# A change to a kernel

A Trainium2 kernel in raw Bass. Each change is traced through the code before it is run; then its result is given, and at the end why.

## The inputs

From the reference program:

~~~python
D_MODEL = 2048
BATCH = 1
SEQ = 256
DEPTH = 1
N_MEM = 256
NORM_EPS = 1e-6
SSD_WIDTH = D_MODEL // 2
SSD_HEAD_DIM = 64
SSD_HEADS = SSD_WIDTH // SSD_HEAD_DIM
SSD_GROUPS = 2
SSD_HEADS_PER_GROUP = SSD_HEADS // SSD_GROUPS
SSD_STATE = 128
SSD_CONV = 4
SSD_CHUNK = 128
SSD_CONV_DIM = SSD_WIDTH + 2 * SSD_GROUPS * SSD_STATE
SSD_IN = SSD_WIDTH + SSD_CONV_DIM + SSD_HEADS
RWKV_WIDTH = D_MODEL - SSD_WIDTH
RWKV_HEAD_DIM = 64
RWKV_HEADS = RWKV_WIDTH // RWKV_HEAD_DIM
RWKV_DECAY_RANK = 96
RWKV_AAA_RANK = 96
RWKV_GATE_RANK = 256
RWKV_IN = 3 * RWKV_WIDTH + RWKV_DECAY_RANK + RWKV_AAA_RANK + RWKV_GATE_RANK
RWKV_LN_EPS = 64e-5
MIX_WIDTH = SSD_WIDTH + RWKV_WIDTH
D_IN = SSD_IN + RWKV_IN
XATTN_HEADS = 4
XATTN_HEAD_DIM = D_MODEL // XATTN_HEADS
D_FF = 4 * D_MODEL
GRID_W = 64
CTX_LEN = 256
D_MIX = D_MODEL
HEAD_DIM = 128
NA_WIDTH = D_MIX // 2
NA_HEADS = NA_WIDTH // HEAD_DIM
NA_KH = 8
NA_KW = 16
FN_WIDTH = D_MIX // 4
FN_GROUPS = 4
HY_ORDER = 2
HY_BANDS = 16
def setup_inputs(seed=0):
    out = dict(first_inputs(seed))
    for name, value in second_inputs(seed + 1).items():
        if name != "x":
            out[name + "_2"] = value
    return out
def setup_inputs(seed=0):
    import zlib
    import numpy as np
    out = dict(_drawn_inputs(seed))
    spreads = {}
    factors = {'norm_mix_g': 2.709,
     'ssd_conv_b': 6.753,
     'ssd_norm_g': 4.999,
     'rwkv_w2': 7.308,
     'rwkv_a0': 4.184,
     'rwkv_k_k': 4.581,
     'rwkv_k_a': 3.123,
     'rwkv_ln_w': 8.0,
     'rwkv_ln_b': 8.0,
     'norm_x_g': 8.0,
     'norm_mem_g': 8.0,
     'norm_ffn_g': 3.398,
     'final_norm_g': 2.852,
     'norm1_g_2': 8.0,
     'norm2_g_2': 21.844,
     'na_rpb_2': 64.0,
     'hy_conv_b_2': 40.078,
     'hy_b1_2': 7.274,
     'hy_b2_2': 8.0,
     'hy_freq_2': 8.0,
     'hy_bias_2': 8.0,
     'mix_norm_g_2': 35.392,
     'ffn_conv_b_2': 24.304,
     'final_norm_g_2': 20.679}
    for name, (base, spread) in spreads.items():
        noise = np.random.default_rng([zlib.crc32(name.encode()), seed]).standard_normal(out[name].shape)
        drawn = base * np.exp(spread * noise) if base else spread * noise
        out[name] = jnp.asarray(drawn.astype(out[name].dtype))
    for name, factor in factors.items():
        out[name] = (out[name] * factor).astype(out[name].dtype)
    return out
~~~

## The kernel

This version passes the check below. Parts that the changes do not touch are left out, as marked.

~~~python
from contextlib import ExitStack
from itertools import accumulate, islice
import concourse.bass as bass
from concourse import mybir
F32 = mybir.dt.float32
F32R = mybir.dt.float32r
ACT = mybir.ActivationFunctionType
ALU = mybir.AluOpType
AX_X = mybir.AxisListType.X
ADD, SUB, MUL, MAX, MIN = ALU.add, ALU.subtract, ALU.mult, ALU.max, ALU.min
P = 128
T = 256
NR = 10
# ... lines 14 to 20 left out
WC = 4
# ... lines 22 to 26 left out
CN = 512
# ... lines 28 to 38 left out
    out, at = {}, 0
# ... lines 40 to 43 left out
class Count:
    def __init__(self, sem, by):
        self.sem, self.by, self.n, self.points, self.total = sem, by, 0, {}, 0
    def up(self, *points):
        self.n += self.by
        for point in points:
            self.points[point] = self.n
        return self.sem, self.by
    def at(self, *point):
        return self.sem, self.points.get(point[0] if len(point) == 1 else point, self.by)
    def now(self):
        return self.sem, self.n
    def end(self):
        return self.sem, max(self.total, self.by)
# ... lines 58 to 78 left out
        self.parts, self.seen, self.due = list(parts), set(), 0.0
# ... lines 80 to 90 left out
    def beside(self, product, every=1.0):
        for weight in product:
            self.due = min(self.due, 0.0) + every * (1.0 if weight is None else weight)
            while self.due > 0 and self.parts:
                self.due -= self.step()
# ... lines 96 to 110 left out
    for _ in range(n):
# ... lines 112 to 116 left out
    for _ in range(n):
        yield next(steps)
def weave(main, extra, per, times=1):
    n = 0
    for weight in main:
        yield weight
        n += 1
        if n % per == 0:
            for other in islice(extra, times):
                yield other
# ... lines 127 to 135 left out
def build(nc, A_, out):
    top = ExitStack()
    with top:
        counts = []
        def count(name, by=1):
            counts.append(Count(top.enter_context(nc.semaphore("s_" + name)), by))
# ... lines 142 to 144 left out
        def scope(side="left"):
# ... lines 146 to 159 left out
        SF = new("sf", [P, 31, 2])
# ... lines 161 to 163 left out
        HX = new("h1", [P, 16, 2 * T], F32R)
        HH, HL = HX[:, :, 0:T], HX[:, :, T:2 * T]
# ... lines 166 to 177 left out
        DT = new("dt", [16, 4, T])
        RS1 = new("rs1", [P, T])
# ... lines 180 to 194 left out
        rk, new = scope("right")
        RK = new("rk", [P, 28, T + 1])
# ... lines 197 to 259 left out
        CH = new("chi", [P, 16, T], F32R)
        CL = new("clo", [P, 16, T], F32R)
# ... lines 262 to 313 left out
        def col(name, j=0, rows=P):
            return PK[0:rows, off[name] + j:off[name] + j + 1]
        def cols_of(name, j, n):
            return PK[:, off[name] + j:off[name] + j + n]
        w_in = [landing(f"chunk{i}") for i in range(NR)]
# ... lines 319 to 322 left out
        res, xat, ctx, ff1, sn = (Stage(count, n) for n in ("res", "xattn", "ctx", "ffn1", "norm2"))
        inn, nat, hyn, fou, mgd, ff2 = (Stage(count, n) for n in ("inner", "na", "hyena", "fourier", "merged", "ffn2"))
        d_pk, d_mt, d_m1, d_sel = (landing(n) for n in ("pk", "mt", "m1", "sel"))
        d_x0 = [landing(f"x0_{g}") for g in range(4)]
        d_h1, d_h3, d_df0, d_spec, d_mem, d_w2, d_g2 = (landing(n) for n in ("h1", "h3", "df0", "spec", "mem", "w2", "g2"))
        d_stg = [landing(f"stg{i}") for i in range(4)]
        d_xt, d_kx, d_cx, d_ms, d_df, d_fc, d_sp, d_out = (landing(n) for n in ("xt", "kx", "cx", "ms", "df", "fc", "sp", "out"))
# ... lines 330 to 338 stand in the diff
                ck = min(CS // group[0][1], 4)
                ids = [[] for _ in group]
                for (c0, n), mine in zip(group, ids):
                    PL[name].append((len(blocks_made), c0, n, mine))
                    blocks_made.append(by)
                for k in range(0, kt, ck):
                    m = min(ck, kt - k)
                    for (c0, n), mine in zip(group, ids):
                        mine.append(chunk(w, k0, k, m, c0, n))
                        yield
        def in_order(blocks):
            return sorted((i, bi, ci, g, n, k0, m, ids) for bi, (g, c0, n, ids) in enumerate(blocks)
                          for ci, (i, k0, m) in enumerate(ids))
        def cols(a, b, step=CN):
            return [(c, min(step, b - c)) for c in range(a, b, step)]
        def plan_ada(name, a, b):
            PL[name] = []
            for n in range(a, b):
                PL[name].append((n, []))
                for k in range(0, 16, 2):
                    PL[name][-1][1].append(chunk("ada_w_2", 0, k, 2, 512 * n, 512))
                    plain.add(len(chunks) - 1)
                    if n >= NA0:
                        summed[len(chunks) - 1] = n, k // 2, PL[name][-1][1]
                    yield
        def made(steps):
# ... lines 365 to 372 stand in the diff
        made(woven)
        made(plan("out", "w_out", 0, 16, cols(0, 2048, 256), "v", 2))
        made(plan("xq", "xattn_wq", 0, 16, cols(0, 2048, 256), "v"))
        made(plan("xo", "xattn_wo", 0, 16, cols(0, 2048, 256), "v", 2))
        woven = plan_ada("ada2", NA0, 22)
        for i in range(4):
            made(weave(plan(f"up{i}", "ffn_w1", 0, 16, cols(2048 * i, 2048 * i + 2048, 256), "v"), woven if i else iter(()), WF))
            made(weave(plan(f"dn{i}", "ffn_w2", 16 * i, 16, cols(0, 2048, 256), "v"), woven, WF))
        woven = plan_ada("ada3", 22, 24)
        for name, c in (("k2c", 1024), ("v2c", 2048), ("k2x", 1024), ("v2x", 2048)):
            made(weave(plan(name, "w_in_2", 0, 16, cols(c, c + 1024, 512 if name[0] == "v" else 256), "a"), woven, WC))
        made(plan("q2", "w_in_2", 0, 16, cols(0, 1024), "a"))
        made(plan("fh", "w_in_2", 0, 16, cols(3072, 5120), "a"))
        made(plan("outa", "w_out_2", 0, 8, cols(0, 2048, 256), "v"))
        made(plan("outb", "w_out_2", 8, 8, cols(0, 2048, 256), "v", 2))
        for i in range(4):
            made(plan(f"ga{i}", "ffn_w_up_2", 0, 16, cols(1408 * i, 1408 * i + 1408, 256), "v", 1 if i else 2))
            made(plan(f"uu{i}", "ffn_w_up_2", 0, 16, cols(5632 + 1408 * i, 5632 + 1408 * i + 1408, 256), "v"))
            made(plan(f"dd{i}", "ffn_w_down_2", 11 * i, 11, cols(0, 2048, 256), "v"))
        halved = [i for i in range(len(chunks)) if i not in plain]
        nth = {i: n for n, i in enumerate(halved)}
        upto = list(accumulate(i not in plain for i in range(len(chunks))))
        def reach(i, ahead):
            return min(halved[min(upto[i] - 1 + ahead, len(halved) - 1)], i + NR - 4 + ahead)
        def view(t, i):
# ... lines 398 to 404 stand in the diff
            return view(WHI[nth[i] % NH], i)
        def raw(i):
            return view(WRAW[i % NR], i)
        def low(i):
            return view(WLO[i % NR], i)
        def product_done(e, name):
            e.wait_ge(*mm.at("chunk", final(name)))
        def tile_of(g, q):
            return PSUM[:, 2 * (g % 2) + q // 2, (q % 2) * T:(q % 2) * T + T]
        def banks_free(e, g):
            if g < 2:
                return
            if blocks_made[g - 2] == "a":
# ... lines 418 to 420 left out
        def last_ends(e, name):
            for g, _, _, _ in PL[name][-2:]:
                e.wait_ge(*(ev_a if blocks_made[g] == "a" else ev_v).at("blk", g))
        def split_hi(e, i):
            if i not in plain:
# ... lines 426 to 428 left out
                e.activation(high(i), raw(i), ACT.Copy).then_inc(*hi.up(i))
        def split_lo(e, i):
            if i in summed:
                rows_v(e, *summed[i])
            if i not in plain:
                e.wait_ge(*hi.at(i))
                e.tensor_tensor(low(i), raw(i), high(i).bitcast(F32), SUB).then_inc(*lo.up(i))
        def no_split(e, i):
            pass
        def stream(e, split, ahead, blocks, evac=None, post=None, carry=None, per=1, last=None):
            done = []
            t = 0
            for i, bi, ci, g, n, k0, m, ids in in_order(blocks):
                split(e, reach(i, ahead))
                if bi == 0 and carry:
                    carry(e, ci)
                if last and bi == len(blocks) - 1:
                    last(e, ci)
                if post and done:
# ... lines 448 to 462 stand in the diff
                        need(e, k0 + m - 1)
                    if k0 == 0:
                        banks_free(e, g)
                    nt = len(at) * len(pairs)
                    w_hi, w_lo = high(i), low(i)
# ... lines 468 to 481 stand in the diff
                                if ends:
                                    x.then_inc(*mm.up(*ends))
                    if bi == 0 and carry:
                        carry(e, ci)
                    yield
        def gemm_wide_p(e, blocks, X, need, carry=None, each_k=False):
            for i, bi, ci, g, n, k0, m, ids in in_order(blocks):
                e.wait_ge(*lo.at(i))
                singly = each_k and bi == 0 and k0 == 0
                if bi == 0 and not singly:
                    need(e, k0 + m - 1)
                if k0 == 0:
                    banks_free(e, g)
                w_hi, w_lo = high(i), low(i)
                nt = n // 128
                for j, kk in [(j, kk) for kk in range(m) for j in range(nt)] if singly else [(j, kk) for j in range(nt) for kk in range(m)]:
                    s, k = 128 * j, k0 + kk
                    if singly and j == 0:
                        need(e, k)
                    last = i == ids[-1][0] and kk == m - 1
                    e.matmul(both_of(g, j), w_hi[:, kk, s:s + 128], X[:, k, :], start=k == 0, stop=False, skip_group_check=True)
                    x = e.matmul(first_of(g, j), w_lo[:, kk, s:s + 128], X[:, k, 0:T], start=False, stop=last, skip_group_check=True)
                    ends = [("tile", g, j)] if last else []
                    if j == nt - 1 and kk == m - 1:
                        ends.append(("chunk", i))
                    if ends:
                        x.then_inc(*mm.up(*ends))
                if bi == 0 and carry:
                    carry(e, ci)
# ... lines 511 to 517 left out
        def gemm_tok_p(e, blocks, lhs, need):
            for bi, (g, c0, n, ids) in enumerate(blocks):
                for i, k0, m in ids:
                    e.wait_ge(*lo.at(i))
                    if bi == 0:
                        need(e, k0 + m - 1)
                    if k0 == 0:
                        banks_free(e, g)
                    w_hi, w_lo = high(i), low(i)
                    for r, (XH, XL, sl) in enumerate(lhs):
                        o = tok_tile(g, r, n)
                        for kk in range(m):
                            k = k0 + kk
                            last = i == ids[-1][0] and kk == m - 1
                            e.matmul(o, XH[:, k, sl], w_hi[:, kk, 0:n], start=k == 0 and r * n % 512 == 0, stop=False,
                                     skip_group_check=True)
                            e.matmul(o, XL[:, k, sl], w_hi[:, kk, 0:n], start=False, stop=False, skip_group_check=True)
                            x = e.matmul(o, XH[:, k, sl], w_lo[:, kk, 0:n], start=False, stop=last, skip_group_check=True)
                            per = 512 // n
                            ends = [("tile", g, t) for t in range(r - r % per, r + 1)] if last and r % per == per - 1 else []
                            if kk == m - 1 and r == len(lhs) - 1:
                                ends.append(("chunk", i))
# ... lines 540 to 544 left out
        def tok_stream(e, split, ahead, blocks, nr, evac=None, last=None):
            for bi, (g, c0, n, ids) in enumerate(blocks):
                for ci, (i, k0, m) in enumerate(ids):
                    split(e, reach(i, ahead))
                    if last and bi == len(blocks) - 1:
                        last(e, ci)
# ... lines 551 to 556 left out
        def ada_first_a(e):
            for g in range(4):
                e.dma_start(X0[:, 4 * g:4 * g + 4, :], A_["x"][:, 4 * g:4 * g + 4, :]).then_inc(*d_x0[g].up("all"))
            e.dma_start(MT[:, :], A_["mats"]).then_inc(*d_mt.up("all"))
# ... lines 561 to 569 left out
        def ada_p(e, name, mo, weight=None):
# ... lines 571 to 575 left out
            for n, ids in PL[name]:
                for ci, (i, k0, m) in enumerate(ids):
# ... lines 578 to 584 left out
                    if ci % 2:
# ... lines 586 to 591 left out
                        x.then_inc(*mm.up(*(ends + [("ada", n)] if k0 == 14 else ends)))
# ... lines 593 to 621 left out
        def rows_v(e, n, ci, ids):
# ... lines 623 to 626 left out
            if ci:
                e.wait_ge(*ada.v.at("sum", before))
            for kk in range(2):
                w, by = raw(i)[:, kk, :], SF[:, k0 + kk, 0:1]
# ... lines 631 to 634 left out
            x.then_inc(*ada.v.up(("sum", i)))
# ... lines 636 to 665 left out
        def norm_a(e, s, src, tmp, rs, n_eps, H, gain=None, shift=None, need=None):
# ... lines 667 to 670 left out
            for g in range(1, 4):
                if g > 1:
                    e.wait_ge(*s.g.at("sum", g - 1))
# ... lines 674 to 695 left out
        def norm_g(e, s, tmp):
            yield
            for g in range(1, 4):
# ... lines 699 to 702 left out
                e.tensor_tensor(tmp[:, 0:4, :], tmp[:, 0:4, :], tmp[:, 4:8, :], ADD).then_inc(*s.g.up(("sum", g)))
# ... lines 704 to 711 left out
        def norm_p(e, s, tmp, need=None):
# ... lines 713 to 716 left out
            e.wait_ge(*s.g.at("sum", 3))
# ... lines 718 to 765 left out
        def sums_a(e, s, src, tmp, rs, rc=None, weight=None):
            e.activation(tmp[:, 0:4, :], src[:, 0:4, :], ACT.Square).then_inc(*s.a.up(("sq", 0)))
            yield weight
            for g in range(1, 4):
                if g > 1:
                    e.wait_ge(*s.g.at("sum", g - 1))
# ... lines 772 to 780 left out
        def sums_g(e, s, tmp):
            for g in range(1, 4):
# ... lines 783 to 785 left out
                e.tensor_tensor(tmp[:, 0:4, :], tmp[:, 0:4, :], tmp[:, 4:8, :], ADD).then_inc(*s.g.up(("sum", g)))
        def sums_p(e, s, tmp, column=False, weight=None):
            yield from idle(7, weight)
            e.wait_ge(*s.g.at("sum", 3))
# ... lines 790 to 817 left out
        def mem_high(e, g):
            e.wait_ge(*mm.at("chunk", PL["in_rwkv"][-1][3][g][0]))
# ... lines 820 to 827 left out
        def load_filters(e):
            e.dma_start(ZT[:, :], A_["zt"]).then_inc(*d_h1.up())
            e.dma_start(FW1[:, :], A_["hy_w1"]).then_inc(*d_h1.up())
            e.dma_start(FW2[:, :], A_["hy_w2"]).then_inc(*d_h1.up("all"))
            e.dma_start(FW3[:, :], A_["hy_w3"]).then_inc(*d_h3.up())
            e.dma_start(WN[:, :, :, :].rearrange("p a b t -> p (a b t)"), A_["win"]).then_inc(*d_h3.up("all"))
            e.dma_start(DF0[:, :, :, :].rearrange("p a b t -> p (a b t)"), A_["dft"][:, 0:1024]).then_inc(*d_df0.up("all"))
# ... lines 835 to 876 left out
        def spectrum_v(e):
            d = [HD[:, i, :] for i in range(3)]
            yield
            for layer, bias in enumerate(("hy_b1", "hy_b2")):
                e.wait_ge(*spt.p.at("layer", layer))
                e.tensor_scalar(d[0], PSUM[0:64, 6 + layer, 0:T], col(bias, rows=64), col("hy_freq", rows=64), ADD,
# ... lines 883 to 926 left out
        def ssd_evac_v(e, g, q, t, what):
            e.wait_ge(*mm.at("tile", g, q))
            if t == 0:
                e.wait_ge(*fn.v.at("rs"))
            ps = tile_of(g, q)
            if t < 8:
                x = e.tensor_tensor(ZZ[:, t, :], ps, RS1[:, :], MUL)
# ... lines 934 to 940 stand in the diff
                e.wait_ge(*ev_v.at("ssd", t))
                e.activation(ZZ[:, t, :], ZZ[:, t, :], ACT.Silu).then_inc(*ssd.a.up(("gate", t)))
        def rwkv_evac_v(e, g, q, t, what):
# ... lines 944 to 949 stand in the diff
            e.wait_ge(*ev_v.at("ssd", 20))
            e.wait_ge(*fills.at("xpad"))
            for n, j in enumerate(CONV):
                b = AC[:, j % 2, :]
                if n > 1:
                    e.wait_ge(*ssd.a.at("xs", n - 2))
# ... lines 956 to 960 left out
            d = [DT[0:16, i, :] for i in range(4)]
            e.tensor_scalar(d[0], d[0], col("dt_bias", rows=16), None, ADD).then_inc(*ssd.v.up())
# ... lines 963 to 1047 left out
        def ssd_a(e):
# ... lines 1049 to 1058 left out
            e.activation(d[1], d[1], ACT.Ln, bias=col("one", rows=16)).then_inc(*ssd.a.up("ln"))
# ... lines 1060 to 1189 left out
        def row(j):
            return (j + 2) % 28
        def UU(a, b):
            return RK[:, row(a):row(a) + b - a, 1:T + 1]
        def U(j):
            return RK[:, row(j), 1:T + 1]
# ... lines 1196 to 1222 left out
        def load_w2(e, hf):
            c = slice(512 * hf, 512 * hf + 512)
            e.dma_start(BT[0:96, 0, :], A_["rw2"][:, c]).then_inc(*d_w2.up())
            e.dma_start(KT[0:96, 0, :], A_["ra2"][:, c]).then_inc(*d_w2.up(("half", hf)))
        def mixing_g(e):
            e.tensor_tensor(M1C[:, 1:10, 0:64], M1C[:, 1:10, 0:64], M1C[:, 1:10, 64:128], ADD).then_inc(*rw.g.up())
            e.tensor_tensor(M1C[:, 0, 0:64], ident[:, 0:64], ident[:, 64:128], ADD).then_inc(*rw.g.up("masks"))
            for n in range(14):
# ... lines 1231 to 1233 left out
                e.tensor_tensor(RING[n % 3], RK[:, row(2 * n):row(2 * n) + 2, 0:T], UU(2 * n, 2 * n + 2), SUB).then_inc(*rw.g.up(("shift", n)))
        def half_g(e, hf):
            c0, p0 = 512 * hf, 4 * hf
# ... lines 1237 to 1248 left out
            e.tensor_tensor(rr, rr, kq, MUL).then_inc(*rw.g.up(("rk", hf)))
            yield
            yield 0.5
            e.wait_ge(*rw.v.at("kk", hf))
# ... lines 1253 to 1266 left out
            e.dma_start(G2, A_["rg2"].rearrange("(k p) n -> p k n", p=P)[:, :, c0:c0 + 512]).then_inc(*d_g2.up(("half", hf)))
# ... lines 1268 to 1273 left out
            if hf:
                e.wait_ge(*rw.p.at("s3", 1))
                e.dma_start(XT[:, :, :], A_["x"]).then_inc(*d_xt.up("all"))
# ... lines 1277 to 1307 left out
        def half_v(e, hf):
# ... lines 1309 to 1340 left out
            e.tensor_tensor(KK[:, :, :], KK[:, :, :], two(4), MUL).then_inc(*rw.v.up(("kk", hf)))
# ... lines 1342 to 1353 left out
            pairs = [Pair(hf, 0), Pair(hf, 1)]
# ... lines 1355 to 1381 left out
        def pair_v(e, hf, tq):
# ... lines 1383 to 1399 left out
            e.wait_ge(rw.v.sem, rw.v.n - 1)
# ... lines 1401 to 1425 left out
        def half_a(e, hf):
# ... lines 1427 to 1441 left out
            x.then_inc(*rw.a.up(("kk", hf)))
# ... lines 1443 to 1534 left out
        def half_p(e, hf):
# ... lines 1536 to 1569 left out
            pairs = [Pair(hf, 0), Pair(hf, 1)]
# ... lines 1571 to 1739 left out
        def xk_evac_v(e, g, q, t, what):
# ... lines 1741 to 1743 left out
            e.tensor_tensor(stage(t), tile_of(g, q), RS2, MUL).then_inc(*ev_v.up((what, g), ("kx", t)))
# ... lines 1745 to 1756 left out
        def mix_a(e, g):
# ... lines 1758 to 1760 left out
            e.activation(HH[:, 4 * g:4 * g + 4, :], mixed_of(g), ACT.Copy).then_inc(*mx.a.up(("hi", g)))
        def mix_v(e, g):
            e.wait_ge(*mx.a.at("hi", g))
            e.tensor_tensor(HL[:, 4 * g:4 * g + 4, :], mixed_of(g), HH[:, 4 * g:4 * g + 4, :].bitcast(F32), SUB).then_inc(*mx.v.up(("lo", g)))
# ... lines 1765 to 1774 left out
        def first_part_v(e, g, q, t, what):
            e.wait_ge(*mm.at("tile", g, q))
            e.scalar_tensor_tensor(XT[:, t, :], tile_of(g, q), MOD[:, 32 + t, 0:1], XT[:, t, :], MUL, ADD).then_inc(*ev_v.up((what, g)))
# ... lines 1778 to 1845 left out
        def xhead_v(e, hd):
# ... lines 1847 to 1863 left out
            for d in range(4):
                dt = 4 * hd + d
                e.wait_ge(*xat.a.at("oh", dt))
                e.tensor_tensor(HL[:, dt, :], PSUM[:, 6 + d % 2, 0:T], HH[:, dt, :].bitcast(F32), SUB).then_inc(*xat.v.up(("o", dt)))
                yield
        def xhead_a(e, hd):
# ... lines 1870 to 1888 left out
            for d in range(4):
                dt = 4 * hd + d
                e.wait_ge(*xat.p.at("pv", dt))
                e.activation(HH[:, dt, :], PSUM[:, 6 + d % 2, 0:T], ACT.Copy).then_inc(*xat.a.up(("oh", dt)))
# ... lines 1893 to 1910 left out
            e.scalar_tensor_tensor(r, r, 0.0, RS[:, 0, :], MAX, MUL).then_inc(*ev_v.up(("up", i, t)))
# ... lines 1912 to 1920 left out
        def up_post_a(e, i, t):
# ... lines 1922 to 1927 left out
            e.activation(HH[:, t, :], r, ACT.Copy).then_inc(*ff1.a.up(("hi", i, t)))
        def up_post_v(e, i, t):
            e.wait_ge(*ff1.a.at("hi", i, t))
            e.tensor_tensor(HL[:, t, :], RB[:, t % 4, :], HH[:, t, :].bitcast(F32), SUB).then_inc(*ff1.v.up(("lo", i, t)))
# ... lines 1932 to 1980 left out
        def k2_evac_a(e, half, g, q, t, what):
            e.wait_ge(*mm.at("tile", g, q))
            e.activation(K2[:, t, T * half:T * half + T], tile_of(g, q), ACT.Copy).then_inc(*ev_a.up((what, g), ("k2", half)))
# ... lines 1984 to 1986 left out
        def q2_evac_a(e, g, q, t, what):
            e.wait_ge(*mm.at("tile", g, q))
            e.activation(QT2[:, t, :], tile_of(g, q), ACT.Copy).then_inc(*ev_a.up((what, g), ("q2", t)))
        def fh_evac_a(e, g, q, t, what):
            e.wait_ge(*mm.at("tile", g, q))
            if t == 4:
                e.wait_ge(*fills.at("hpad"))
            e.activation(FT[:, t, :] if t < 4 else HY[:, t - 4, 1:T + 1], tile_of(g, q), ACT.Copy).then_inc(*ev_a.up((what, g), ("fh", t)))
        def na_g(e, h):
            if h == 0:
                product_done(e, "v2x")
                e.dma_start(MS[:, :, :].rearrange("p a t -> p (a t)"), A_["namask"]).then_inc(*d_ms.up("all"))
            if h > 1:
                e.wait_ge(*nat.v.at("s", 2 * (h - 2) + 1))
            e.dma_start(BI[:, h % 2, :, :], A_["bias"][h].rearrange("(a p) t -> p a t", p=P)).then_inc(*d_bi[h % 2].up(("head", h)))
# ... lines 2002 to 2341 left out
        def gate_evac_a(e, i, g, q, t, what):
# ... lines 2343 to 2345 left out
            if before is None:
                e.wait_ge(*fills.at("gpad"))
# ... lines 2348 to 2402 left out
            e.wait_ge(*ff2.a.at("hi", gt))
            e.tensor_tensor(FL[:, t, :], UB[:, t % 4, :], FH[:, t, :].bitcast(F32), SUB).then_inc(*ff2.v.up(("lo", gt)))
        def sync(e):
            e.dma_start(PK[:, :], A_["pack"]).then_inc(*d_pk.up("all"))
            for i in range(len(chunks)):
                j = i - NR
                if j in summed:
# ... lines 2410 to 2416 stand in the diff
            e.wait_ge(*d_out.end())
        def tensor(e):
            side = Side(then(lambda e: e.wait_ge(*d_mt.at("all")), e), sums_p(e, fn, TM1, False, 0.3), idle(1), spectrum_p(e))
            side.beside(gemm_p(e, PL["in_ssd"], [(HH, HL)], lambda e, k: e.wait_ge(*fn.v.at("lo", k // 4))), RSPEC)
# ... lines 2421 to 2427 stand in the diff
            extra = ada_p(e, "ada1", MO0[:, :], WA)
            side.beside(weave(gemm_p(e, PL["xk"], [(HH, HL)], lambda e, k: e.wait_ge(*mem.v.at("lo", k // 4))), extra, WK, 2), RW)
            side.beside(weave(gemm_tok_p(e, PL["xv"], [(HH, HL, slice(0, 128)), (HH, HL, slice(128, 256))], lambda e, k: None),
                              extra, WV, 2), RW)
            made(extra)
            e.wait_ge(*ada.v.at("mod", NA0 - 1))
# ... lines 2434 to 2440 left out
            for b in range(4):
                side.beside(gemm_wide_p(e, PL["xq"][2 * b:2 * b + 2], GX, lambda e, k: None if b else e.wait_ge(*res.v.at("lo", "out", k)),
                                        (lambda e, ci: ci == 3 and factor_p(e, "out", ACC[:, :])) if b == 0 else None), 1.4)
                side.parts.append(xhead_p(e, b))
            side.beside(gemm_wide_p(e, PL["xo"][0:2], HX, lambda e, k: e.wait_ge(*xat.v.at("o", 4 * (k // 4) + 3))), 2.0)
            side.rest()
            for _ in gemm_wide_p(e, PL["xo"][2:], HX, lambda e, k: None):
# ... lines 2448 to 2450 left out
            for i in range(4):
# ... lines 2452 to 2454 left out
                side.beside(weave(gemm_wide_p(e, PL[f"up{i}"], GX, lambda e, k: None if i else e.wait_ge(*res.v.at("lo", "xo", k)),
                                              (lambda e, ci: ci == 3 and factor_p(e, "xo", ACC[:, :])) if i == 0 else None),
                                  here, WF))
                side.beside(weave(gemm_wide_p(e, PL[f"dn{i}"], HX, lambda e, k: e.wait_ge(*ff1.v.at("lo", i, k))),
                                  extra, WF))
            made(extra)
            side.rest()
            def inner_sums(e, ci):
                if ci == 1:
                    factor_p(e, "dn3", ACC[:, :])
                    factor_p(e, "dn3", AC2[:, :], 5, "acc2")
            def ctx_ready(e, k):
# ... lines 2467 to 2473 stand in the diff
            made(extra)
            side = Side(idle(2), then(lambda e: gather_p(e, 23, ACM), e))
            for b in range(2):
                side.beside(gemm_p(e, PL["q2"][b:b + 1], [(GH, GL)], lambda e, k: None), RNA)
                if b == 0:
                    side.parts.append(na_p(e))
            side.parts.append(group_p(e, 0, 8, 1024, 7))
            side.beside(gemm_p(e, PL["fh"][:3], [(GH, GL)], lambda e, k: None), RNA)
            side.rest()
            made(gemm_p(e, PL["fh"][3:], [(GH, GL)], lambda e, k: None))
# ... lines 2484 to 2490 left out
            side.beside(gemm_p(e, PL["outa"], [(GH, GL)], lambda e, k: e.wait_ge(*mgd.v.at("lo", 4 * (k // 4)))), RHY)
# ... lines 2492 to 2498 left out
            for i in range(4):
                for _ in gemm_wide_p(e, PL[f"ga{i}"], GX, lambda e, k: None if i else e.wait_ge(*(sn.v.at("lo1", k) if k < 4 else sn.v.at("lo", k // 4))),
                                     None, i == 0):
                    pass
                for _ in gemm_wide_p(e, PL[f"uu{i}"], GX, lambda e, k: None):
                    pass
                for _ in gemm_wide_p(e, PL[f"dd{i}"], FX, lambda e, k: e.wait_ge(*ff2.v.at("lo", 11 * i + k))):
                    pass
            factor_p(e, "dd3", ACA[:, :])
        def vector(e):
# ... lines 2509 to 2512 left out
            side = Side(then(ada_first_v, e), sums_v(e, fn, RS1[:, :], None, 0.3), then(fn.ended, e), spectrum_v(e))
            side.beside(stream(e, lo_to, 2, PL["in_ssd"], ssd_evac_v, None, lambda e, ci: ci < 2 and x_low(e, 2 + ci)), RSPEC)
# ... lines 2515 to 2517 left out
            side.beside(stream(e, lo_to, 2, PL["in_rwkv"], rwkv_evac_v, last=lambda e, ci: ci and mem_low(e, ci - 1)), 1.25)
# ... lines 2519 to 2524 left out
            side.beside(weave(stream(e, lo_to, 2, PL["xk"], xk_evac_v), extra, WK, 2), RW)
            side.beside(weave(tok_stream(e, lo_to, 2, PL["xv"], 2, last=lambda e, ci: ci and mix_v(e, ci - 1)), extra, WV, 2), RW)
# ... lines 2527 to 2541 left out
            for b in range(4):
                side.beside(stream(e, lo_to, 2, PL["xq"][2 * b:2 * b + 2], lambda e, g, q, t, what: q_evac_v(e, g, q, 4 * b + t, what),
                                   None, out_carry if b == 0 else None), 1.4)
                side.parts.append(xhead_v(e, b))
# ... lines 2546 to 2551 left out
            for _ in stream(e, lo_to, 2, PL["xo"][2:], lambda e, g, q, t, what: add_v(e, "xo", g, q, 4 + t, what),
# ... lines 2553 to 2559 left out
            side = Side(idle(6), norm_v(e, ctx, CX, TM, RS[:, 1, :], CH, CL, lambda j: GS[:, 0, j:j + 1],
# ... lines 2561 to 2625 left out
        def scalar(e):
# ... lines 2627 to 2668 left out
            for _ in stream(e, hi_to, 3, PL["xo"][2:], None, lambda e, t: next_a(e, "xo", 4 + t, "norm_ffn_g"),
# ... lines 2670 to 2676 left out
            side = Side(idle(6), norm_a(e, ctx, CX, TM, RS[:, 1, :], "eps6", CH, lambda j: GS[:, 0, j:j + 1],
                                        lambda j: MOD[:, j, 1:2], lambda e: e.wait_ge(*d_cx.at("all"))))
            extra = mod_a(e, "ada2", hi_to, WA)
            for i in range(4):
# ... lines 2681 to 2684 left out
                side.beside(weave(stream(e, hi_to, 3, PL[f"up{i}"], lambda e, g, q, t, what: up_evac_a(e, i, g, q, t, what),
                                         lambda e, t: up_post_a(e, i, t), xo_carry if i == 0 else None),
                                  here, WF))
                side.beside(weave(stream(e, hi_to, 3, PL[f"dn{i}"], None, (lambda e, t: both_squares_a(e, t)) if i == 3 else None,
# ... lines 2689 to 2697 left out
            side.beside(weave(stream(e, hi_to, 3, PL["k2c"], lambda e, g, q, t, what: k2_evac_a(e, 1, g, q, t, what)), extra, WC))
            side.beside(weave(tok_stream(e, hi_to, 3, PL["v2c"], 2, lambda e, *tile: v2_evac_a(e, 1, *tile)), extra, WC))
            side.rest()
            inn.ended(e)
            made(weave(stream(e, hi_to, 3, PL["k2x"], lambda e, g, q, t, what: k2_evac_a(e, 0, g, q, t, what)), extra, WC))
            made(weave(tok_stream(e, hi_to, 3, PL["v2x"], 2, lambda e, *tile: v2_evac_a(e, 0, *tile)), extra, WC))
            made(extra)
            side = Side()
            for b in range(2):
                side.beside(stream(e, hi_to, 3, PL["q2"][b:b + 1], lambda e, g, q, t, what: q2_evac_a(e, g, q, 4 * b + t, what)), RNA)
                if b == 0:
                    side.parts.append(na_a(e))
            side.parts.append(group_a(e, 0, 8, 1024, 7))
# ... lines 2711 to 2713 left out
            side.beside(stream(e, hi_to, 3, PL["fh"][3:], lambda e, g, q, t, what: fh_evac_a(e, g, q, 12 + t, what),
                               last=lambda e, ci: ci in (3, 5) and merged_high(e, 2 * ci - 6)))
# ... lines 2716 to 2735 left out
            for i in range(4):
                for _ in stream(e, hi_to, 3, PL[f"ga{i}"], lambda e, g, q, t, what: gate_evac_a(e, i, g, q, t, what),
                                lambda e, t: gate_post_a(e, i, t)):
                    pass
                for _ in stream(e, hi_to, 3, PL[f"uu{i}"], lambda e, g, q, t, what: uu_evac_a(e, i, g, q, t, what), lambda e, t: uu_post_a(e, i, t),
                                lambda e, ci: ci < 1 and gate_post_a(e, i, 10)):
                    pass
                for _ in stream(e, hi_to, 3, PL[f"dd{i}"], None,
# ... lines 2744 to 2749 left out
        def gpsimd(e):
            ada_first_g(e)
            e.wait_ge(*d_x0[3].at("all"))
            load_filters(e)
            sums_g(e, fn, TM1)
            fn.ended(e)
            spectrum_g(e)
            spt.ended(e)
            e.wait_ge(*d_spec.at("all"))
            e.memset(XB[:, :, 0:3], 0.0).then_inc(*fills.up("xpad"))
            e.memset(RK[:, :, 0:1], 0.0).then_inc(*fills.up("zpad"))
            e.dma_start(M1[:, :], A_["mats1"]).then_inc(*d_m1.up("all"))
            e.dma_start(SEL[:, :], A_["sel"]).then_inc(*d_sel.up("all"))
            e.wait_ge(*ssd.p.at("yd", 1))
            e.dma_start(MX[:, :, :], A_["mem"]).then_inc(*d_mem.up("all"))
            ssd.ended(e)
            load_w2(e, 0)
            sums_g(e, mem, TM2)
            mixing_g(e)
# ... lines 2769 to 2783 left out
            e.dma_start(CX[:, :, :], A_["ctx"]).then_inc(*d_cx.up("all"))
            for _ in norm_g(e, ctx, TM):
# ... lines 2786 to 2789 left out
            e.memset(HY[:, :, 0:1], 0.0).then_inc(*fills.up())
            e.memset(HY[:, :, T + 1:T + 2], 0.0).then_inc(*fills.up("hpad"))
            for h in range(8):
                for _ in na_g(e, h):
                    pass
            nat.ended(e)
            e.dma_start(DF[:, :, :, :].rearrange("p a b t -> p (a b t)"), A_["dft"]).then_inc(*d_df.up("all"))
            e.dma_start(FC[:, :], A_["fft"]).then_inc(*d_fc.up("all"))
            load_spec(e, 0)
            for _ in hyena_g(e):
# ... lines 2800 to 2803 left out
            e.memset(GP[:, :, 0:1], 0.0).then_inc(*fills.up())
            e.memset(GP[:, :, T + 1:T + 2], 0.0).then_inc(*fills.up("gpad"))
# ... lines 2806 to 2813 left out
        with nc.Block() as block:
            @block.sync
            def _(e):
                sync(e)
            @block.tensor
            def _(e):
                tensor(e)
            @block.vector
            def _(e):
                vector(e)
            @block.scalar
            def _(e):
                scalar(e)
            @block.gpsimd
            def _(e):
                gpsimd(e)
def _layout(inp):
# ... lines 2831 to 2833 left out
    def cols(v, n=None):
        v = np.asarray(v).reshape(-1)
        return np.ascontiguousarray(v.reshape(-1, 128).T)
# ... lines 2837 to 2841 left out
    def tiles(v):
        return np.concatenate([cols(r) for r in v], axis=1)
    mu = a["rwkv_mu"][0]
    mu = np.concatenate([cols(mu[:3072]), padded(mu[3072:3168]), padded(mu[3168:3264]), cols(mu[3264:])], axis=1)
    one = np.ones((128, 1), f)
    parts = {
        "norm_mix_g": cols(a["norm_mix_g"]), "conv_w": tiles(a["ssd_conv_w"][0, :, 0]), "conv_b": cols(a["ssd_conv_b"]),
        "ssd_g": cols(a["ssd_norm_g"]), "ssd_d": cols(np.repeat(a["ssd_d"][0], 64)), "dt_bias": padded(a["ssd_dt_bias"]),
        "a_log": padded(a["ssd_a_log"]), "mu": mu, "w0": cols(a["rwkv_w0"]), "a0": cols(a["rwkv_a0"]),
        "k_k": cols(a["rwkv_k_k"]), "k_a": cols(a["rwkv_k_a"]), "r_k": cols(a["rwkv_r_k"]), "ln_w": cols(a["rwkv_ln_w"]),
# ... lines 2852 to 2903 left out
    row, cc = t // 64, t % 64
# ... lines 2905 to 2928 left out
~~~

## The check

Each version is built for the chip and then run in the instruction-level simulator with its race detector on. The run must end, and the outputs must be finite and agree with the reference within bounds. A version can fail by a data race, a semaphore race, a deadlock, NaN or inf, wrong values, a read of memory that it has not written, or a refusal by the build. The simulator fills memory that was never written with NaN and refuses most reads of bytes that still belong to an earlier tile.

## Change 1, to the kernel above

~~~diff
--- before.py
+++ after.py
@@ -330,9 +330,20 @@
         d_bi = [landing("bi0"), landing("bi1")]
         fills = count("fills")
         chunks, blocks_made, plain, summed = [], [], set(), {}
+        def rows_of(w, k, m, c0, n):
+            return A_[w][k * P:(k + m) * P, c0:c0 + n].rearrange("(k p) n -> p k n", p=P)
         def chunk(w, k0, k, m, c0, n):
-            chunks.append((A_[w][(k0 + k) * P:(k0 + k + m) * P, c0:c0 + n].rearrange("(k p) n -> p k n", p=P), m, n))
+            chunks.append(([(0, n, rows_of(w, k0 + k, m, c0, n))], m, n))
             return len(chunks) - 1, k, m
+        def plan_gathered(name, w, parts, by):
+            n = sum(width for _, width in parts)
+            at = [sum(width for _, width in parts[:j]) for j in range(len(parts))]
+            ids = []
+            PL[name].append((len(blocks_made), parts[0][0], n, ids))
+            blocks_made.append(by)
+            for k in range(0, 16, 4):
+                chunks.append(([(a, width, rows_of(w, k, 4, c0, width)) for a, (c0, width) in zip(at, parts)], 4, n))
+                ids.append((len(chunks) - 1, k, 4))
         def plan(name, w, k0, kt, spans, by, together=1):
             PL[name] = []
             for group in [spans[:together]] + [[span] for span in spans[together:]]:
@@ -365,8 +376,9 @@
             for _ in steps:
                 pass
         PL = {}
-        made(plan("in_ssd", "w_in", 0, 16, cols(0, 2560) + [(2560, 128)], "v"))
-        made(plan("in_rwkv", "w_in", 0, 16, cols(2576, 5648, 256) + [(5648, 224), (5840, 256)], "v"))
+        made(plan("in_ssd", "w_in", 0, 16, cols(0, 2560), "v"))
+        plan_gathered("in_ssd", "w_in", [(5648, 96), (2560, 16)], "v")
+        made(plan("in_rwkv", "w_in", 0, 16, cols(2576, 5648, 256) + [(5744, 128), (5840, 256)], "v"))
         woven = plan_ada("ada1", 0, NA0)
         made(weave(plan("xk", "xattn_wk", 0, 16, cols(0, 2048, 256), "v"), woven, WK, 2))
         made(weave(plan("xv", "xattn_wv", 0, 16, cols(0, 2048, 256), "a"), woven, WV, 2))
@@ -398,7 +410,7 @@
             _, m, n = chunks[i]
             return t[:, 0:m * n].rearrange("p (m n) -> p m n", n=n)
         def landed(e, i):
-            e.wait_ge(w_in[i % NR].sem, 16 * (i // NR + 1))
+            e.wait_ge(*w_in[i % NR].at(i))
         def final(name):
             return PL[name][-1][-1][-1][0]
         def high(i):
@@ -448,15 +460,15 @@
                     post(e, done.pop(0))
                 yield
                 if i == ids[-1][0]:
-                    nt = per * (2 if n == 224 else n // 128)
+                    nt = per * max(1, n // 128)
                     for q in range(nt):
                         if evac:
                             evac(e, g, q, t, "blk" if q == nt - 1 else "part")
                         done.append(t)
                         t += 1
-        def gemm_p(e, blocks, pairs, need, starts=None, carry=None):
+        def gemm_p(e, blocks, pairs, need, carry=None):
             for bi, (g, c0, n, ids) in enumerate(blocks):
-                at = starts(n) if starts else [128 * j for j in range(n // 128)]
+                at, wide = [128 * j for j in range(max(1, n // 128))], min(n, 128)
                 for ci, (i, k0, m) in enumerate(ids):
                     e.wait_ge(*lo.at(i))
                     if bi == 0:
@@ -468,14 +480,14 @@
                     for j, s in enumerate(at):
                         for r, (XH, XL) in enumerate(pairs):
                             q = j * len(pairs) + r
-                            o = tile_of(g, q)
+                            o = tile_of(g, q)[0:wide, :]
                             for kk in range(m):
                                 k = k0 + kk
                                 last = i == ids[-1][0] and kk == m - 1
-                                e.matmul(o, w_hi[:, kk, s:s + 128], XH[:, k, :], start=k == 0 and q % 2 == 0, stop=False,
+                                e.matmul(o, w_hi[:, kk, s:s + wide], XH[:, k, :], start=k == 0 and q % 2 == 0, stop=False,
                                          skip_group_check=True)
-                                e.matmul(o, w_hi[:, kk, s:s + 128], XL[:, k, :], start=False, stop=False, skip_group_check=True)
-                                x = e.matmul(o, w_lo[:, kk, s:s + 128], XH[:, k, :], start=False, stop=last, skip_group_check=True)
+                                e.matmul(o, w_hi[:, kk, s:s + wide], XL[:, k, :], start=False, stop=False, skip_group_check=True)
+                                x = e.matmul(o, w_lo[:, kk, s:s + wide], XH[:, k, :], start=False, stop=last, skip_group_check=True)
                                 ends = [("tile", g, t) for t in range(q - q % 2, q + 1)] if last and (q % 2 or q == nt - 1) else []
                                 if kk == m - 1 and j == len(at) - 1 and r == len(pairs) - 1:
                                     ends.append(("chunk", i))
@@ -934,7 +946,9 @@
             elif t < 20:
                 x = e.tensor_tensor(XB[:, t - 8, 3:T + 3], ps, RS1[:, :], MUL)
             else:
-                x = e.tensor_tensor(DT[:, 0, :], ps[0:16, :], RS1[0:16, :], MUL)
+                e.wait_ge(*fills.at("zpad"))
+                e.tensor_tensor(U(24)[0:96, :], ps[0:96, :], RS1[0:96, :], MUL)
+                x = e.tensor_tensor(DT[:, 0, :], ps[96:112, :], RS1[96:112, :], MUL)
             x.then_inc(*ev_v.up((what, g), ("ssd", t)))
         def gate_a(e, t):
             if t < 8:
@@ -944,6 +958,7 @@
             e.wait_ge(*mm.at("tile", g, q))
             if t == 0:
                 e.wait_ge(*fills.at("zpad"))
+            t += t > 23
             e.tensor_tensor(U(t), tile_of(g, q), RS1[:, :], MUL).then_inc(*ev_v.up((what, g), ("rwkv", t)))
         CONV = [8, 9, 10, 11] + list(range(8))
         def ssd_v(e):
@@ -2410,7 +2425,8 @@
                     e.wait_ge(*ada.v.at("sum", j))
                 elif j >= 0:
                     e.wait_ge(*mm.at("chunk", j))
-                e.dma_start(raw(i), chunks[i][0]).then_inc(*w_in[i % NR].up())
+                for a, n, rows in chunks[i][0]:
+                    e.dma_start(raw(i)[:, :, a:a + n], rows).then_inc(*w_in[i % NR].up(i))
             for j in range(3, 16, 4):
                 e.wait_ge(*sn.v.at("final", j))
                 e.dma_start(out[:, j - 3:j + 1, :], XT[:, j - 3:j + 1, :]).then_inc(*d_out.up())
@@ -2421,7 +2437,7 @@
             side.rest()
             e.wait_ge(*spt.a.end())
             side = Side(ssd_p(e), then(psum_of_ssd_read, e), sums_p(e, mem, TM2, True), idle(12))
-            side.beside(gemm_p(e, PL["in_rwkv"], [(HH, HL)], lambda e, k: None, lambda n: [0, 96] if n == 224 else [0, 128]), 1.25)
+            side.beside(gemm_p(e, PL["in_rwkv"], [(HH, HL)], lambda e, k: None), 1.25)
             side.rest()
             e.wait_ge(*mem.a.end())
             side = Side(half_p(e, 0), half_p(e, 1))
@@ -2467,7 +2483,7 @@
                 e.wait_ge(*ctx.v.at("lo", 3))
             extra = mod_p(e, "ada3", ACM, WA)
             last_ends(e, "dn3")
-            made(weave(gemm_p(e, PL["k2c"], [(CH, CL)], ctx_ready, None, inner_sums), extra, WC))
+            made(weave(gemm_p(e, PL["k2c"], [(CH, CL)], ctx_ready, inner_sums), extra, WC))
             made(weave(gemm_tok_p(e, PL["v2c"], [(CH, CL, slice(0, 128)), (CH, CL, slice(128, 256))], lambda e, k: None), extra, WC))
             made(weave(gemm_p(e, PL["k2x"], [(GH, GL)], lambda e, k: e.wait_ge(*inn.v.at("lo", k // 4))), extra, WC))
             made(weave(gemm_tok_p(e, PL["v2x"], [(GH, GL, slice(0, 128)), (GH, GL, slice(128, 256))], lambda e, k: None), extra, WC))
~~~

### Trace

1. The diff, hunk by hunk.
- `chunk` now stores a list of `(offset, width, rows)`, and `plan_gathered` builds 4-row chunks from several column ranges.
- `in_ssd`'s last block becomes 5648..5743 (96 columns) plus 2560..2575 (16), n=112. `in_rwkv`'s block (5648,224) becomes (5744,128).
- `landed` waits on a recorded point of `w_in`.
- `stream` counts `max(1, n // 128)` tiles. `gemm_p` drops `starts` and uses `wide` columns, writing `tile_of(g, q)[0:wide, :]`.
- `ssd_evac_v` at t=20 waits for `zpad`, then writes `U(24)[0:96]` and `DT[:, 0, :]`.
- `rwkv_evac_v` shifts t past 24.
- `sync` issues one DMA per part. The two `gemm_p` calls lose the `starts` argument.

2. Chunk numbering. Before, the (2560,128) block had ck = min(CS//128, 4). `plan_gathered` steps k = 0, 4, 8, 12, giving four chunks with m=4. A block of 448 or 512 elements per partition is no larger than the 4x224 one the old code already held. The `view` slice `t[:, 0:m * n]` becomes 448 elements, and `_, m, n = chunks[i]` still unpacks three fields. The tuples `(id, k, 4)` match what `in_order` unpacks. `blocks_made` gets one entry, so the g parity of later blocks is unchanged.

3. Column order. `at` is [0, 96], so columns 0..95 hold w_in 5648..5743 and columns 96..111 hold 2560..2575. `ps[0:96]` is therefore the decay projection and `ps[96:112]` is dt. The split matches.

4. Can a chunk be consumed with only one of its two DMAs landed? For chunk i the loop calls `w_in[i % NR].up(i)` twice. Each adds 16, and `points[i]` is overwritten by the second value. Say the slot stood at 32: the points become 48, then 64, and `landed` waits for 64. The Trainium skill's DMA page says only the full count means all data landed, and warns about two DMAs sharing a semaphore. Here the wait covers the sum of both, so no partial mix reaches it. The next fill of the slot sits behind `mm.at("chunk", j)`, whose matmul needed the split of the landed data. Later chunks in the slot take their own recorded points, where the old formula would now be 16 too low.

5. Matmul for n=112. `at` = [0], `wide` = 112, and `o` covers PSUM partitions 0..111 and 256 columns. The first matmul has k=0 and q=0, so start is set. The last triple has `stop=last`, and `q == nt - 1` gives the tile point. The reads `ps[0:96]` and `ps[96:112]` lie within the 112 written partitions. For n=128 and above `wide` is 128, as before.

6. Operands of the new vector instructions. `ps[96:112]` and `RS1[96:112]` both start at partition 96, one in PSUM and one in SBUF. The output starts at partition 0. The VectorE page's two-SBUF-input hang does not apply, since only one input is in SBUF. Only one tensor input is in PSUM. No objection arises here.

7. Numbering of rwkv tiles. The twelve 256-wide blocks give t = 0..23. The 128 block is t=24, moved to 25 (5744..5871), and the last block is moved to 26 and 27. So `U(25)`, `U(26)` and `U(27)` keep their old contents over 128 partitions. `mem_high` uses `PL["in_rwkv"][-1][3][g]`, still the last block.

8. Could the new `zpad` wait stall vector for ever? GpSimd sets `zpad` after `spectrum_g`, `spt.ended(e)` and `d_spec`. Vector's t=20 evacuation lies inside `side.beside(stream(... PL["in_ssd"] ...), RSPEC)`, with `spectrum_v` as a side part. If `spectrum_v` had steps left then, vector would wait for GpSimd while GpSimd's spectrum waits for vector. `RSPEC` and the number of spectrum steps are left out, so this stays a possibility, not a finding. The old wait stood in `in_rwkv`, one product later.

9. Is the `U(24)` write published? It has no increment of its own, but the DT instruction behind it on the same queue carries `("ssd", 20)`, and later rwkv increments follow. The VectorE page describes the queue as FIFO, and the next op waits for the pipe to empty. The wait lines of `mixing_g` (1231 to 1233) are left out.

10. Who writes all of `U(24)`? `row(24)` = 26, so it is `RK[:, 26, 1:257]`. Before, the 224 block with starts 0 and 96 gave tile 24 columns 5648..5775, and `U(t)` was written on all 128 partitions. Now the evacuation writes only `U(24)[0:96, :]`. `e.memset(RK[:, :, 0:1], 0.0)` covers column 0 alone. Partitions 96..127, columns 1..256, have no printed writer as RK.

11. Who reads them? `mixing_g` at n=12 computes `RK[:, 26:28, 0:T] - UU(24, 26)` into `RING[0]`. Both operands span all 128 partitions, and `UU(24, 26)` is `RK[:, 26:28, 1:T + 1]`. So partitions 96..127 of row 26 are read without having been written under that name, on every schedule. No hunk narrows this read or adds a fill.

12. Would it matter numerically? `load_w2` fills `BT[0:96]`, so the later product probably contracts 96 rows and the outputs may not see the junk. That does not remove the read itself. Possibly the spectrum's buffers lie under RK, since `zpad` guards the writes there. The bytes would then hold another buffer's data instead of fill; the layout is left out.

13. Weighing. The DMA counts, PSUM range, column split and tile renumbering hold. The `zpad` wait could close a cycle, depending on unseen pacing. The certain fault is the 32 unwritten partitions of `U(24)`, which `mixing_g` reads in full. The forecast is a read of unwritten memory. The remaining hope is that those bytes carry earlier finite data that the check tolerates.

Verdict before the run: it reads memory that it has not written, or goes out of bounds (chance of passing: 30 in 100).

### Result

The version read memory that it had not written, or went out of bounds.

~~~text
RuntimeError: Attempt to read data for sbuf tensor rk (id: 56) accessed memory that's partially uninitialized
~~~

## Trying a fix

Steps 10 and 11 found this fault: the message's tensor `rk` is `RK`, and its unwritten bytes are partitions 96..127 of `U(24)`. The message names no partitions. The repair has to fill that tile before `zpad`, ahead of both the partial write and the full-width reads.

~~~diff
--- before.py
+++ after.py
@@ -2774,4 +2774,5 @@
             e.wait_ge(*d_spec.at("all"))
             e.memset(XB[:, :, 0:3], 0.0).then_inc(*fills.up("xpad"))
+            e.memset(U(24), 0.0).then_inc(*fills.up())
             e.memset(RK[:, :, 0:1], 0.0).then_inc(*fills.up("zpad"))
             e.dma_start(M1[:, :], A_["mats1"]).then_inc(*d_m1.up("all"))
~~~

The fill gives all 128 partitions of `U(24)` finite bytes, and its counted increment is part of `zpad`, for which vector already waits before it overwrites 0..95. The recorded points of `fills` move up by themselves. `RK` column 0 is filled at the same place, so the space is probably free. Risks left are a left-out wait on the unrecorded point `("rwkv", 24)`, and an earlier buffer under row 26. Both look less likely than a pass. Chance of passing: 82 in 100.

The patched version passed the check.

The run confirms that the fill before `zpad` ends the refused read and that the outputs agree; the patched version was not run on a chip. The patch cures the fault and keeps the whole change, for one more GpSimd instruction ahead of `zpad` that also fills partitions 0..95, which vector overwrites. Whether a left-out line waits on `("rwkv", 24)` or a buffer lies under row 26 was a guess; the run showed no fault from either. The sentence that the repair "has to fill that tile before `zpad`" is too strict: a fill of partitions 96..127 alone need not come before `zpad`, though it must come before their first read, and a narrower read would also do if nothing else reads those partitions.

## Why change 1 failed

The check decides the case: an instruction such as `mixing_g`'s subtraction may read only bytes already written. Before the change, the evacuation of tile 24's 128-column product into `U(24)` was that write.

On a chip those partitions of the failing version would hold stale bytes. The original and patched versions agree with the reference, one with product columns there and one with zeros, so finite contents seem not to reach the output. Stale NaN was not run and later consumers are left out, so harm is unclear.

The trace in hindsight. Steps 10 and 11 decided it. That `mixing_g` is the instruction refused remains likely, since the message names none.

Step 9 is false in "The VectorE page describes the queue as FIFO": the strict-FIFO wording is on the PSUM and TensorE pages. It also leans on "the next op waits for the pipe to empty", though the VectorE page says DRAIN is no data-visibility fence and an op that is not held starts earlier. The patched version keeps that pair, and a simulator pass settles nothing about the chip.

The `zpad` stall doubted in step 8 is settled for the simulator: the patched version has the same wait and ends.

The 4x224 size in step 2 rested on the left-out `CS`. Step 12's contraction over 96 rows and buffer overlap were guesses.

To carry over. When a change narrows a tile's write to fewer partitions, check every later read of that buffer for full-partition slices, including grouped ones such as `UU(24, 26)`, and find who writes the remaining partitions first.
